# A change to a kernel

A Trainium2 kernel in raw Bass. Each change is traced through the code before it is run; then its result is given, and at the end why.

## The inputs

From the reference program:

~~~python
D_MODEL = 1024
BATCH = 1
SEQ = 1024
DEPTH = 1
CHUNK = 64
EPS = 1e-6
GDN_HEADS = 8
GDN_DK = 64
GDN_DV = 64
CONV_K = 4
GDN_QK = GDN_HEADS * GDN_DK
GDN_V = GDN_HEADS * GDN_DV
GDN_CONV_W = 2 * GDN_QK + GDN_V
FOX_HEADS = 8
FOX_DH = 64
FOX_W = FOX_HEADS * FOX_DH
Q_BLOCK = 128
N_BRANCH = 2
SPLIT_SIZES = (GDN_CONV_W, GDN_V, GDN_HEADS, GDN_HEADS,
               FOX_W, FOX_W, FOX_W, FOX_W, FOX_HEADS,
               N_BRANCH * D_MODEL)
D_IN = sum(SPLIT_SIZES)
kernel_name = "hybrid_gdn_fox_gated_merge"
_drawn_inputs = setup_inputs
def setup_inputs(seed: int = 0) -> dict:
    key = jax.random.key(seed)
    ks = jax.random.split(key, 20)
    f32 = jnp.float32
    nrm = lambda k, shape, scale: jax.random.normal(k, shape, f32) * scale
    gain = lambda k, shape: 1.0 + 0.02 * jax.random.normal(k, shape, f32)
    dt = jnp.exp(jax.random.uniform(ks[5], (DEPTH, GDN_HEADS), f32,
                                    math_log(0.001), math_log(0.1)))
    return {
        'x': jax.random.normal(ks[0], (BATCH, SEQ, D_MODEL), f32),
        'norm_w': gain(ks[1], (DEPTH, D_MODEL)),
        'w_in': nrm(ks[2], (DEPTH, D_MODEL, D_IN), D_MODEL ** -0.5),
        'gate_b': nrm(ks[3], (DEPTH, N_BRANCH * D_MODEL), 0.02),
        'conv_w': nrm(ks[4], (DEPTH, CONV_K, GDN_CONV_W), CONV_K ** -0.5),
        'a_log': jnp.log(jax.random.uniform(ks[6], (DEPTH, GDN_HEADS), f32, 1.0, 16.0)),
        'dt_bias': dt + jnp.log(-jnp.expm1(-dt)),
        'gdn_norm_w': gain(ks[7], (DEPTH, GDN_DV)),
        'f_bias': 2.0 + 0.1 * jax.random.normal(ks[8], (DEPTH, FOX_HEADS), f32),
        'fox_qn_w': gain(ks[9], (DEPTH, FOX_DH)),
        'fox_kn_w': gain(ks[10], (DEPTH, FOX_DH)),
        'fox_on_w': gain(ks[11], (DEPTH, FOX_DH)),
        'w_up_gdn': nrm(ks[12], (DEPTH, GDN_V, D_MODEL), GDN_V ** -0.5),
        'w_up_fox': nrm(ks[13], (DEPTH, FOX_W, D_MODEL), FOX_W ** -0.5),
        'w_out': nrm(ks[14], (DEPTH, D_MODEL, D_MODEL), D_MODEL ** -0.5),
        'final_norm_w': gain(ks[15], (D_MODEL,)),
    }
def setup_inputs(seed=0):
    import zlib
    import numpy as np
    out = dict(_drawn_inputs(seed))
    spreads = {}
    factors = {'norm_w': 3.235,
     'gate_b': 8.0,
     'gdn_norm_w': 8.0,
     'f_bias': 3.153,
     'fox_qn_w': 8.0,
     'fox_kn_w': 8.0,
     'fox_on_w': 8.0,
     'final_norm_w': 2.86}
    for name, (base, spread) in spreads.items():
        noise = np.random.default_rng([zlib.crc32(name.encode()), seed]).standard_normal(out[name].shape)
        drawn = base * np.exp(spread * noise) if base else spread * noise
        out[name] = __import__('jax').numpy.asarray(drawn.astype(out[name].dtype))
    for name, factor in factors.items():
        out[name] = (out[name] * factor).astype(out[name].dtype)
    return out
~~~

## The kernel

This version passes the check below. Parts that the changes do not touch are left out, as marked.

~~~python
from contextlib import ExitStack
import concourse.bass as bass
from concourse import mybir
F32 = mybir.dt.float32
F32R = mybir.dt.float32r
I32 = mybir.dt.int32
ALU = mybir.AluOpType
ACT = mybir.ActivationFunctionType
ds = bass.ds
P = 128
HALF = 512
EPS = 1e-6
# ... lines 13 to 19 stand in the diff
    H = a_log.shape[1]
    KT = D // P
    NT = S // P
    PAIRS = H // 2
    CONV = conv_w.shape[1]
# ... lines 25 to 29 left out
    COL_FOX = COL_A + H
    COL_F = COL_FOX + 4 * HW
    COL_GATE = COL_F + H
# ... lines 33 to 38 stand in the diff
    rows_dram = nc.dram_tensor("rows_scratch", [3, H, S], F32, kind="Internal").ap()
    y_dram = nc.dram_tensor("y_scratch", [PAIRS * P, S], F32, kind="Internal").ap()
    m_dram = nc.dram_tensor("m_scratch", [D, S], F32, kind="Internal").ap()
    fox_dram = nc.dram_tensor("fox_scratch", [N_FOX * P, S], F32, kind="Internal").ap()
    ctx = ExitStack()
    with ctx:
        def sem(name):
            return ctx.enter_context(nc.semaphore(name))
        def sb(name, shape, dt=F32, where=ctx):
            return where.enter_context(nc.sbuf_tensor(name, shape, dt))
        pj = ctx.enter_context(nc.psum_tensor("pj", [P, 2, HALF], F32))
        pa = ctx.enter_context(nc.psum_tensor("pa", [P, 2, HALF], F32))
        pb = ctx.enter_context(nc.psum_tensor("pb", [P, 2, HALF], F32))
# ... lines 52 to 57 left out
        ident = sb("ident", [P, P])
# ... lines 59 to 66 left out
        lnb_tok, g_tok, c_tok, b_tok, bg_tok, kt_tok = (toks[:, n] for n in range(6))
# ... lines 68 to 75 left out
        def alone(eng):
            eng.sem_inc(passed, 1)
# ... lines 78 to 83 left out
        def split_hi(act, m, m2, slot):
            act.wait_ge(w_loaded[slot], loads_of(m2, slot))
            if not (isinstance(m, int) and m < 2):
                act.wait_ge(pj_done, 2 * (m - 1))
            nc.scalar.activation(w_hi[:, slot], w_raw[:, slot], ACT.Copy).then_inc(w_hi_done, 1)
        def split_lo(dve, m, slot):
            dve.wait_ge(w_hi_done, m + 1)
            nc.vector.tensor_tensor(w_lo[:, slot], w_raw[:, slot], w_hi[:, slot].bitcast(F32),
                                    ALU.subtract).then_inc(w_ready, 1)
# ... lines 93 to 104 left out
        def project_up(pe, q, slot, half, k, y_hi, y_lo, o, up_hi, up_lo):
# ... lines 106 to 109 left out
            cols = slice(HALF * half, HALF * half + HALF)
            nc.tensor.matmul(o, up_hi[:, slot, k], y_hi[:, k, cols], start=(k == 0), stop=False)
            nc.tensor.matmul(o, up_hi[:, slot, k], y_lo[:, k, cols], start=False, stop=False)
            last = nc.tensor.matmul(o, up_lo[:, slot, k], y_hi[:, k, cols], start=False, stop=(k == PAIRS - 1))
            if k == PAIRS - 1:
                last.then_inc(up_done, 1)
# ... lines 116 to 122 stand in the diff
        zg = sb("zg", [P, PAIRS, S], where=outer)
        st = outer.enter_context(ExitStack())
        xc = sb("xc", [P, CONV - 1 + S], where=st)
# ... lines 126 to 136 left out
        levf = sb("levf", [P, len(LEVELS) + 1, P], where=st)
        masks = sem("masks")
        masks_done = sem("masks_done")
# ... lines 140 to 166 left out
        with nc.Block() as block:
# ... lines 168 to 196 left out
            def _(pool):
                made = [0]
                def link(ins):
                    made[0] += 1
                    ins.then_inc(masks, 1)
                    pool.wait_ge(masks, made[0])
# ... lines 203 to 219 left out
                def same_block(dst, b):
                    v = dst.rearrange("p (n b) -> p n b", b=b)
                    link(nc.gpsimd.memset(dst, 1.0))
                    link(nc.gpsimd.affine_select(v, v, pattern=[[-b, P // b], [0, b]], base=0,
                                                 channel_multiplier=1, compare_op=ALU.is_ge, fill=0.0))
                    link(nc.gpsimd.affine_select(v, v, pattern=[[b, P // b], [0, b]], base=b - 1,
                                                 channel_multiplier=-1, compare_op=ALU.is_ge, fill=0.0))
                same_block(sbm[:, 0], 1)
                for n, b in enumerate((1,) + LEVELS):
                    small, large = sbm[:, n % 2], sbm[:, (n + 1) % 2]
                    same_block(large, 2 * b)
                    link(nc.gpsimd.tensor_tensor(levf[:, n], large, small, ALU.subtract))
                    link(nc.gpsimd.affine_select(levf[:, n], levf[:, n], pattern=[[1, P]], base=0,
# ... lines 233 to 239 stand in the diff
                act.sem_inc(pj_free, 2)
                act.dma_start(nw_bc, norm_w[0, :].partition_broadcast(P)).then_inc(nw_loaded, 16)
                act.wait_ge(vec_step, 1)
                for dst, src in ((gdn_nw[0:DH], gdn_norm_w), (gdn_nw[DH:P], gdn_norm_w),
# ... lines 244 to 248 left out
                    act.dma_start(dst, src[0].rearrange("(p o) -> p o", o=1)).then_inc(consts_loaded, 16)
                act.wait_ge(vec_step, 2)
                with act.Fori(0, NT // 2) as i:
                    for j in range(2):
# ... lines 253 to 257 left out
                        nc.scalar.activation(stat[:, j:j + 1], stat[:, j:j + 1], ACT.Ln, bias=eps_t,
                                             scale=1.0 / D).then_inc(rstd_step, 1)
                        act.wait_ge(rstd_step, 6 * i + 3 * j + 2)
                        nc.scalar.activation(stat[:, j:j + 1], stat[:, j:j + 1], ACT.Exp,
                                             scale=-0.5).then_inc(rstd_step, 1)
                    for j in range(2):
                        for b in range(2):
                            act.wait_ge(x_turned, 4 * i + 2 * j + b + 1)
                            nc.scalar.activation(h_hi[:, 4 * b:4 * b + 4, ds((2 * i + j) * P, P)],
                                                 pa[:, b].rearrange("p (k c) -> p k c", c=P),
                                                 ACT.Copy).then_inc(h_hi_done, 1)
# ... lines 269 to 271 left out
                nc.scalar.activation(coef, alog_raw, ACT.Exp).then_inc(alog_exp, 1)
                act.wait_ge(vec_step, 10)
                for half in range(2):
                    act.wait_ge(pj_done, half + 1)
                    nc.scalar.activation(u_row[:, HALF * half:HALF * half + HALF], pj[:, half], ACT.Identity,
                                         bias=bias_s, scale=sgn).then_inc(pj_free, 1)
# ... lines 278 to 280 left out
                nc.scalar.activation(e_row, e_row, ACT.Exp, scale=-1.0).then_inc(row_act, 1)
                act.wait_ge(row_act, 2)
                nc.scalar.activation(e_row, e_row, ACT.Ln, bias=1.0).then_inc(row_act, 1)
                def sigmoid_act(n):
# ... lines 285 to 287 left out
                    nc.scalar.activation(ebuf[:, :], ebuf[:, :], ACT.Exp, scale=-1.0).then_inc(exp_done, 1)
                def take_qkv(n, slot, m2, split=True):
                    act.wait_ge(conv_step, CONV * (n - 1))
                    for half in range(2):
                        act.wait_ge(pj_done, 2 * n + half + 1)
                        nc.scalar.activation(xc[:, CONV - 1 + HALF * half:CONV - 1 + HALF * half + HALF],
                                             pj[:, half], ACT.Copy).then_inc(pj_free, 1)
# ... lines 295 to 297 left out
                    nc.scalar.activation(ebuf[:, :], qkv[:, ds(n - 1, 1)].rearrange("p a s -> p (a s)"),
                                         ACT.Exp, scale=-1.0).then_inc(exp_done, 1)
                    sigmoid_act(n)
                def take_z(n, slot, m2):
                    act.wait_ge(silu_step, 2 * (n - 1))
                    for half in range(2):
                        act.wait_ge(pj_done, 2 * n + half + 1)
                        nc.scalar.activation(xc[:, CONV - 1 + HALF * half:CONV - 1 + HALF * half + HALF],
                                             pj[:, half], ACT.Copy).then_inc(pj_free, 1)
                    split_hi(act, n + 1, m2, 1 - slot)
                    act.wait_ge(pj_free, 2 * n + 4)
                    nc.scalar.activation(ebuf[:, :], xc[:, CONV - 1:], ACT.Exp, scale=-1.0).then_inc(exp_done, 1)
# ... lines 310 to 314 left out
                def norms(j):
# ... lines 316 to 320 left out
                    nc.scalar.activation(rst[:, :], rst[:, :], ACT.Exp, scale=-0.5).then_inc(norm_act, 1)
# ... lines 322 to 331 left out
                nc.scalar.activation(b_tok, lnb_tok, ACT.Exp).then_inc(tok_act, 1)
                nc.scalar.activation(bg_tok, bg_tok, ACT.Exp).then_inc(tok_act, 1)
                act.wait_ge(tok_dve, 6)
                nc.scalar.activation(kt_tok, kt_tok, ACT.Exp).then_inc(tok_act, 1)
                nc.scalar.activation(gl[:, :, :], pc[:, 0, 0:2 * NT * H].rearrange("p (c n) -> p c n", c=2),
                                     ACT.Exp).then_inc(tok_act, 1)
# ... lines 338 to 343 left out
            def _(dve):
# ... lines 345 to 378 left out
                nc.vector.tensor_scalar(coef, coef, -1.0, None, ALU.mult).then_inc(vec_step, 1)
                nc.vector.tensor_scalar(fox_nw["q"], fox_nw["q"], -(DH ** -0.5), None, ALU.mult).then_inc(vec_step, 1)
                dve.wait_ge(vec_step, 10)
                dve.wait_ge(row_act, 3)
                nc.vector.scalar_tensor_tensor(sp_row, u_row, 0.0, e_row, ALU.max, ALU.add).then_inc(row_dve, 1)
                dve.wait_ge(row_dve, 1)
                nc.vector.tensor_scalar(sp_row, sp_row, coef, None, ALU.mult).then_inc(row_dve, 1)
                dve.wait_ge(row_dve, 2)
                nc.vector.tensor_tensor_scan(crow[:, :], keep_row, sp_row, 0.0, ALU.mult,
                                             ALU.add).then_inc(row_dve, 1)
# ... lines 389 to 391 left out
                nc.vector.tensor_tensor(rb_row[32:64], rb_row[32:64], crow[32:64], ALU.add).then_inc(row_dve, 2)
                def conv(n, slot):
# ... lines 394 to 396 left out
                    for d in range(CONV):
                        tap = cst[:, ds((CONV - 1 - d) * QKV_T + n - 1, 1)]
                        src = xc[:, CONV - 1 - d:CONV - 1 - d + S]
                        if d == 0:
                            nc.vector.tensor_scalar(y, src, tap, None, ALU.mult).then_inc(conv_step, 1)
                        else:
                            dve.wait_ge(conv_step, CONV * (n - 1) + d)
                            nc.vector.scalar_tensor_tensor(y, src, tap, y, ALU.mult, ALU.add).then_inc(conv_step, 1)
                    sigmoid(n)
                    nc.vector.tensor_tensor(y, y, ebuf[:, :], ALU.mult).then_inc(silu_step, 1)
                def sigmoid(n):
                    dve.wait_ge(exp_done, 3 * (n - 1) + 1)
                    nc.vector.tensor_scalar(ebuf[:, :], ebuf[:, :], LN_MAX, 1.0, ALU.min, ALU.add).then_inc(silu_step, 1)
                    dve.wait_ge(exp_done, 3 * n)
                def normed(j):
                    dve.wait_ge(norm_act, 2 * j + 2)
                    t = qkv[:, ds(j, 1)].rearrange("p a s -> p (a s)")
                    nc.vector.tensor_tensor(t, t, rst[:, :], ALU.mult).then_inc(qk_normed, 1)
# ... lines 415 to 426 left out
                nc.vector.tensor_tensor(bg_tok, lnb_tok, g_tok, ALU.add).then_inc(tok_dve, 1)
# ... lines 428 to 432 left out
                with dve.Fori(0, PAIRS // 2) as i:
                    for j in range(2):
# ... lines 435 to 437 left out
                        nc.vector.scalar_tensor_tensor(zg[:, ds(2 * i + j, 1)].rearrange("p a s -> p (a s)"),
                                                       xc[:, CONV - 1:], gdn_nw, ebuf[:, :],
                                                       ALU.mult, ALU.mult).then_inc(silu_step, 1)
                        normed(2 * i + j + PAIRS)
            @block.tensor
            def _(pe):
                pe.wait_ge(masks_done, 1)
                pe.wait_ge(rows_zeroed, 1)
                pe.wait_ge(consts_loaded, 16 * 13)
                nc.tensor.transpose(pc[:, 1, 0:P], rows_in[:, :], ident[:, :]).then_inc(cst_turned, 1)
# ... lines 448 to 495 left out
        st = outer.enter_context(ExitStack())
        rbm = sb("rbm", [P, H, P], where=st)
# ... lines 498 to 503 stand in the diff
        vfix = sb("vfix", [P, PAIRS, P], where=st)
        qg = sb("qg", [P, PAIRS, P], where=st)
        kbg = sb("kbg", [P, H, DH], where=st)
        ktail = sb("ktail", [P, H, DH], where=st)
        vb = sb("vb", [P, H, DH], where=st)
# ... lines 509 to 513 left out
        oq = xsb[:, 0:4]
        osq = xsb[:, 4:8]
        ors = xsb[:, 0:4]
        o_t = wu[:, :, :].rearrange("p (a b) d -> p a (b d)", b=2)
        rb_loaded = sem("rb_loaded")
        gb_loaded = sem("gb_loaded")
        tile_copied = sem("tile_copied")
        rb_pool = sem("rb_pool")
        gb_pool = sem("gb_pool")
        eg_done = sem("eg_done")
        decay_done = sem("decay_done")
        kv_turned = sem("kv_turned")
        kv_scaled = sem("kv_scaled")
        qg_done = sem("qg_done")
        kk_mm = sem("kk_mm")
# ... lines 529 to 535 stand in the diff
        rr_mm = sem("rr_mm")
        kw_mm = sem("kw_mm")
        kw_out = sem("kw_out")
# ... lines 539 to 546 left out
        o_step = sem("o_step")
        osq_done = sem("osq_done")
        ossq_mm = sem("ossq_mm")
# ... lines 550 to 556 stand in the diff
            return GRP * (h % 2) + h // 2
        def per_head(rows, t):
            return rows.rearrange("p t h -> p (t h)")[:, ds(t * H, H)].unsqueeze(2)
        with nc.Block() as block:
# ... lines 561 to 567 stand in the diff
                    alone(sp)
                    sp.dma_start(gbm[:, :, :], rows_dram[0, :, ds(t * P, P)].partition_broadcast(P)).then_inc(gb_loaded, 16)
                    load_w(sp, N2 + 2 + 2 * t, last_col, 1)
# ... lines 571 to 574 left out
            def _(pool):
                def by_parity(buf):
                    return buf[:, :, :].rearrange("p (b a) c -> p b a c", b=2)
                with pool.Fori(0, NT) as t:
                    tok_by_parity = g_tok.rearrange("p t h -> p (t h)")[:, ds(t * H, H)].rearrange(
                        "p (a b) -> p b a", b=2).unsqueeze(3).broadcast_to([P, 2, GRP, P])
                    pool.wait_ge(qk_mm, 2 * t)
                    pool.wait_ge(qg_done, 2 * t)
                    for n, dst in ((1, kfix), (2, vfix), (0, qfix)):
                        nc.gpsimd.tensor_copy(dst[:, :, :], qkv[:, PAIRS * n:PAIRS * (n + 1), ds(t * P, P)]).then_inc(tile_copied, 1)
# ... lines 585 to 588 left out
                    nc.gpsimd.tensor_tensor(rbm[:, :, :], rbm[:, :, :],
                                            mask_m[:, :].unsqueeze(1).broadcast_to([P, H, P]), ALU.add).then_inc(rb_pool, 1)
                    pool.wait_ge(eg_done, t + 1)
# ... lines 592 to 595 left out
                    nc.gpsimd.tensor_tensor(gbm[:, :, :], gbm[:, :, :],
                                            mask_a[:, :].unsqueeze(1).broadcast_to([P, H, P]), ALU.add).then_inc(gb_pool, 1)
            @block.scalar
            def _(act):
                def take_fox(n, slot, j, t, half):
                    act.wait_ge(pj_done, 2 * n + half + 1)
                    act.wait_ge(fox_stored[half], 32 * t + 16 * j)
                    nc.scalar.activation(fst[:, half], pj[:, half], ACT.Copy).then_inc(pj_free, 1)
                    act.wait_ge(pj_free, 2 * n + half + 3)
                    act.dma_start(fox_dram[ds((2 * t + j) * P, P), HALF * half:HALF * half + HALF],
# ... lines 606 to 631 stand in the diff
                    nc.scalar.activation(wu[:, :, :], pc[:, 1].rearrange("p (h d) -> p h d", d=DH), ACT.Copy).then_inc(kw_out, 1)
                    act.wait_ge(qs_mm, 2 * t + 2)
# ... lines 634 to 640 stand in the diff
                                         scale=1.0 / DH).then_inc(ors_done, 1)
                    act.wait_ge(ors_done, 2 * t + 1)
                    nc.scalar.activation(ors, ors, ACT.Exp, scale=-0.5).then_inc(ors_done, 1)
                    take_fox(n0 + 1, 0, 1, t, 1)
                for half in range(2):
                    act.wait_ge(fox_stored[half], 16 * N_FOX)
            @block.vector
            def _(dve):
# ... lines 649 to 655 stand in the diff
                    nc.vector.tensor_tensor(kbg[:, :, :], k_tok, per_head(bg_tok, t).broadcast_to([P, H, DH]),
# ... lines 657 to 680 stand in the diff
                        rows = slice(DH * parity, DH * parity + DH)
# ... lines 682 to 703 stand in the diff
                        rows = slice(DH * c, DH * c + DH)
                        dve.wait_ge(ks_mm, 2 * t + c + 1)
                        nc.vector.tensor_tensor(u[rows], wu[rows], pa[rows, 0].rearrange("p (h d) -> p h d", d=DH),
                                                ALU.subtract).then_inc(u_done, 1)
                        dve.wait_ge(qs_mm, 2 * t + c + 1)
                        for parity in range(2):
                            rows = slice(DH * parity, DH * parity + DH)
                            block_ = state[rows, :, DH * parity:DH * parity + DH]
                            decay = gl[rows, c, ds(t * H + parity, PAIRS, 2)].unsqueeze(2).broadcast_to([DH, PAIRS, DH])
                            nc.vector.tensor_tensor(block_, block_, decay, ALU.mult).then_inc(s_step, 1)
                        dve.wait_ge(su_mm, 2 * t + c + 1)
                        dve.wait_ge(s_step, 8 * t + 4 * c + 2)
                        for parity in range(2):
                            rows = slice(DH * parity, DH * parity + DH)
                            block_ = state[rows, :, DH * parity:DH * parity + DH]
                            new = pa[rows, 1].rearrange("p (a e) -> p a e", e=P)[:, :, DH * parity:DH * parity + DH]
                            nc.vector.tensor_tensor(block_, block_, new, ALU.add).then_inc(s_step, 1)
# ... lines 721 to 730 stand in the diff
            def _(pe):
                pe.wait_ge(state_zero, 1)
                with pe.Fori(0, NT) as t:
                    n0 = 2 * t + N2
                    done = [0]
                    def fill(count):
                        for _ in range(count):
                            tile, rest = divmod(done[0], 2 * KT)
                            project(pe, n0 + tile, 1 - tile, rest // KT, rest % KT)
                            done[0] += 1
                    pe.wait_ge(tile_copied, 3 * t + 1)
                    pe.wait_ge(ors_done, 2 * t)
                    for p in range(PAIRS):
                        last = nc.tensor.transpose(pc[:, 0, P * p:P * p + P], kfix[:, p], ident[:, :])
                    last.then_inc(kv_turned, 1)
                    pe.wait_ge(tile_copied, 3 * t + 2)
                    for p in range(PAIRS):
                        last = nc.tensor.transpose(pc[:, 1, P * p:P * p + P], vfix[:, p], ident[:, :])
# ... lines 749 to 755 stand in the diff
                            last = nc.tensor.matmul(pa[:, g, P * p:P * p + P], kfix[rows, p], kfix[rows, p],
                                                    start=True, stop=True)
# ... lines 758 to 760 left out
                    for p in range(PAIRS):
                        for g in range(2):
                            rows = slice(DH * g, DH * g + DH)
                            last = nc.tensor.matmul(pb[:, g, P * p:P * p + P], kfix[rows, p], qfix[rows, p],
# ... lines 765 to 789 stand in the diff
                                                start=True, stop=True)
                    last.then_inc(kw_mm, 1)
# ... lines 792 to 798 stand in the diff
                        pe.wait_ge(s_step, 8 * t + 4 * c)
                        for p in range(PAIRS):
                            last = nc.tensor.matmul(pa[rows, 0, P * p:P * p + P], kct[:, p, DH * c:DH * c + DH],
                                                    state[:, p], start=True, stop=True)
                        last.then_inc(ks_mm, 1)
                        pe.wait_ge(qg_done, 2 * t + 2)
                        for p in range(PAIRS):
                            last = nc.tensor.matmul(pb[:, 0, P * p + DH * c:P * p + DH * c + DH], state[:, p],
                                                    qg[:, p, DH * c:DH * c + DH], start=True, stop=True)
                        last.then_inc(qs_mm, 1)
                        fill(1)
# ... lines 810 to 832 left out
        st = ctx.enter_context(ExitStack())
# ... lines 834 to 844 left out
        v_tok = sb("v_tok", [P, NT, P], where=st)
# ... lines 846 to 897 left out
        def split_up_hi(act, p, slot):
            act.wait_ge(up_loaded[slot], 16 * p + 16)
            act.wait_ge(up_done, 4 * p)
            nc.scalar.activation(up_hi[:, slot], up_raw[:, slot], ACT.Copy).then_inc(up_hi_done, 1)
# ... lines 902 to 905 left out
        def gate_exp(act, u, gate_col, psum, dst):
            act.wait_ge(pj_done, u + 1)
            alone(act)
            nc.scalar.activation(dst, psum, ACT.Exp, bias=ngb[:, ds(gate_col, 1)], scale=-1.0).then_inc(pj_free, 1)
        with nc.Block() as block:
            @block.sync
            def _(sp):
# ... lines 913 to 919 left out
                def step(p, more):
                    n0 = 2 * p + N3
# ... lines 922 to 944 left out
            def _(pool):
                pool.wait_ge(ya_ready, 1)
                with pool.Fori(0, PAIRS) as p:
                    for hh in range(2):
# ... lines 949 to 951 left out
                        for b in range(NT):
# ... lines 953 to 959 left out
                            nc.gpsimd.affine_select(dmat[:, w - P:w], dmat[:, w - P:w], pattern=[[-1, P]], base=0,
                                                    channel_multiplier=1, compare_op=ALU.is_ge,
                                                    fill=-NEG).then_inc(d_step, 1)
            @block.scalar
            def _(act):
# ... lines 965 to 972 left out
                def step(p, more):
                    n0 = 2 * p + N3
# ... lines 975 to 1025 left out
                    for i in range(ITEMS):
# ... lines 1027 to 1031 left out
                        nc.scalar.activation(pbuf[:, i % 2, 0:w], pbuf[:, i % 2, 0:w], ACT.Exp, bias=row4[:, i % 2, 0:1],
                                             scale=-1.0, accum_out=row4[:, i % 2, 1:2]).then_inc(p_exp, 1)
# ... lines 1034 to 1076 left out
            def _(dve):
# ... lines 1078 to 1082 left out
                with dve.Fori(0, PAIRS) as p:
                    n0 = 2 * p + N3
# ... lines 1085 to 1166 left out
            def _(pe):
                pe.wait_ge(ya_ready, 1)
                with pe.Fori(0, PAIRS) as p:
                    n0 = 2 * p + N3
                    done = [0]
                    def fill(count):
                        for _ in range(count):
                            unit, k = divmod(done[0], KT + PAIRS)
                            tile, half = divmod(unit, 2)
                            if k < KT:
                                project(pe, n0 + tile, 1 - tile, half, k, banks=1)
                            else:
                                project_up(pe, 2 * p + tile, tile, half, k - KT, ya_hi, ya_lo, pj[:, 1],
                                           up_hi, up_lo)
                            done[0] += 1
# ... lines 1182 to 1253 left out
        st = ctx.enter_context(ExitStack())
# ... lines 1255 to 1276 left out
        with nc.Block() as block:
# ... lines 1278 to 1292 left out
            def _(act):
# ... lines 1294 to 1296 left out
                def step(i, more):
# ... lines 1298 to 1301 left out
                    for j in range(2):
# ... lines 1303 to 1305 left out
                        for half in range(2):
# ... lines 1307 to 1310 left out
                            nc.scalar.activation(gates[:, half], pj[:, half], ACT.Exp, bias=ngb[:, ds(2 * i + j + KT, 1)],
                                                 scale=-1.0).then_inc(pj_free, 1)
# ... lines 1313 to 1366 left out
        st = ctx.enter_context(ExitStack())
# ... lines 1368 to 1385 left out
        with nc.Block() as block:
# ... lines 1387 to 1398 left out
            def _(act):
# ... lines 1400 to 1403 left out
                for t in range(NT):
# ... lines 1405 to 1413 left out
                    nc.scalar.activation(fstat[:, s:s + 1], fstat[:, s:s + 1], ACT.Ln, bias=eps_t,
                                         scale=1.0 / D).then_inc(fsq2_done, 1)
# ... lines 1416 to 1486 left out
~~~

## The check

Each version is built for the chip and then run in the instruction-level simulator with its race detector on. The run must end, and the outputs must be finite and agree with the reference within bounds. A version can fail by a data race, a semaphore race, a deadlock, NaN or inf, wrong values, a read of memory that it has not written, or a refusal by the build. The simulator fills memory that was never written with NaN and refuses most reads of bytes that still belong to an earlier tile.

## Change 1, to the kernel above

~~~diff
--- before.py
+++ after.py
@@ -13,7 +13,8 @@
 NEG = -1e30
 LN_MAX = 1e18
 DH = 64
-LEVELS = (2, 4, 8, 16, 32)
+B = 32
+LEVELS = (2, 4, 8, 16, B)
 def program(nc, x, norm_w, w_in, gate_b, conv_w, a_log, dt_bias, gdn_norm_w, f_bias,
             fox_qn_w, fox_kn_w, fox_on_w, w_up_gdn, w_up_fox, w_out, final_norm_w, out, dbg=None):
     _, S, D = x.shape
@@ -33,6 +34,7 @@
     QKV_T = QKV // P
     N_GDN = QKV_T + PAIRS
     N_FOX = 4 * PAIRS
+    NL = len(LEVELS)
     assert S == 2 * HALF and NT == 8 and KT == 8 and PAIRS == 4 and QKV_T == 12
     w_view = w_in[0].rearrange("(k p) n -> p k n", p=P)
     up_view = [w_up_gdn[0].rearrange("(k p) n -> p k n", p=P), w_up_fox[0].rearrange("(k p) n -> p k n", p=P)]
@@ -116,7 +118,11 @@
         mask_m = sb("mask_m", [P, P])
         mask_a = sb("mask_a", [P, P])
         neg_m1 = sb("neg_m1", [P, P])
-        lev = sb("lev", [P, len(LEVELS), P], I32)
+        lev = sb("lev", [P, P], I32)
+        lev_c = sb("lev_c", [P, NL - 1, B], I32)
+        ident_c = sb("ident_c", [P, B])
+        blk_b = sb("blk_b", [P, P])
+        neg_blk_b = sb("neg_blk_b", [P, P])
         gl = sb("gl", [P, 2, NT * H])
         outer = ctx.enter_context(ExitStack())
         qkv = sb("qkv", [P, QKV_T, S], where=outer)
@@ -233,7 +239,12 @@
                                                  channel_multiplier=-1, compare_op=ALU.is_gt, fill=0.0))
                 same_block(blk_ones[:, :], DH)
                 link(nc.gpsimd.tensor_scalar(neg_m1[:, :], levf[:, 0], -1.0, None, ALU.mult))
-                nc.gpsimd.tensor_copy(lev[:, :, :], levf[:, 1:len(LEVELS) + 1]).then_inc(masks_done, 1)
+                same_block(blk_b[:, :], B)
+                link(nc.gpsimd.tensor_scalar(neg_blk_b[:, :], blk_b[:, :], -1.0, None, ALU.mult))
+                for r in range(0, P, B):
+                    link(nc.gpsimd.tensor_copy(lev_c[r:r + B], levf[r:r + B, 1:NL, r:r + B]))
+                    link(nc.gpsimd.tensor_copy(ident_c[r:r + B], ident[r:r + B, r:r + B]))
+                nc.gpsimd.tensor_copy(lev[:, :], levf[:, NL]).then_inc(masks_done, 1)
             @block.scalar
             def _(act):
                 nc.scalar.preload_act_table_set("natural_log_exp_and_others")
@@ -498,6 +509,8 @@
         gbm = sb("gbm", [P, H, P], where=st)
         rt = sb("rt", [P, H, P], where=st)
         tt = sb("tt", [P, H, P], where=st)
+        rc = sb("rc", [P, H, B], where=st)
+        tc = sb("tc", [P, H, B], where=st)
         xsb = sb("xsb", [P, H, P], where=st)
         kfix = sb("kfix", [P, PAIRS, P], where=st)
         qfix = sb("qfix", [P, PAIRS, P], where=st)
@@ -529,7 +542,13 @@
         qk_mm = sem("qk_mm")
         m_done = sem("m_done")
         a_done = sem("a_done")
-        r_step = sem("r_step")
+        o_sum = sem("o_sum")
+        blocks_done = sem("blocks_done")
+        rc_step = sem("rc_step")
+        tc_done = sem("tc_done")
+        x_spread = sem("x_spread")
+        rt_spread = sem("rt_spread")
+        r_done = sem("r_done")
         t_done = sem("t_done")
         mt_mm = sem("mt_mm")
         mt_out = sem("mt_out")
@@ -550,7 +569,6 @@
         ors_done = sem("ors_done")
         fox_out = sem("fox_out")
         fox_stored = [sem("fox_stored0"), sem("fox_stored1")]
-        NL = len(LEVELS)
         N2 = N_GDN + 1
         GRP = H // 2
         def place(h):
@@ -561,7 +579,7 @@
             @block.sync
             def _(sp):
                 def step(t, last_col):
-                    sp.wait_ge(mt_mm, 2 * NL * t)
+                    sp.wait_ge(mt_mm, (NL + 1) * t)
                     sp.dma_start(rbm[:, :, :], rows_dram[1, :, ds(t * P, P)].partition_broadcast(P)).then_inc(rb_loaded, 16)
                     load_w(sp, N2 + 1 + 2 * t, COL_FOX + P + 2 * P * t, 0)
                     sp.wait_ge(au_mm, 1 * t)
@@ -606,26 +624,21 @@
                                   fst[:, half]).then_inc(fox_stored[half], 16)
                 with act.Fori(0, NT) as t:
                     n0 = 2 * t + N2
-                    split_hi(act, n0 + 1, t + (N2 + 1) // 2, 0)
-                    act.wait_ge(gb_loaded, 16 * t + 16)
-                    act.wait_ge(o_step, 3 * t)
-                    nc.scalar.activation(xsb[:, :, :], gbm[:, :, :], ACT.Exp).then_inc(eg_done, 1)
                     act.wait_ge(rb_pool, 2 * t + 2)
                     nc.scalar.activation(rbm[:, :, :], rbm[:, :, :], ACT.Exp).then_inc(decay_done, 1)
+                    act.wait_ge(gb_loaded, 16 * t + 16)
+                    act.wait_ge(o_step, 2 * t)
+                    nc.scalar.activation(xsb[:, :, :], gbm[:, :, :], ACT.Exp).then_inc(eg_done, 1)
+                    split_hi(act, n0 + 1, t + (N2 + 1) // 2, 0)
                     act.wait_ge(gb_pool, 2 * t + 2)
                     nc.scalar.activation(gbm[:, :, :], gbm[:, :, :], ACT.Exp).then_inc(decay_done, 1)
-                    act.wait_ge(qg_done, 2 * t + 2)
-                    for l in range(NL):
-                        for g in range(2):
-                            act.wait_ge(mt_mm, 2 * NL * t + 2 * l + g + 1)
-                            act.wait_ge(rr_mm, 2 * NL * t + 2 * l + g - 1 if l else 2 * NL * t)
-                            nc.scalar.activation(xsb[:, GRP * g:GRP * g + GRP], pa[:, g].rearrange("p (h c) -> p h c", c=P),
-                                                 ACT.Copy, scale=-1.0).then_inc(mt_out, 1)
-                        if l == 1:
-                            take_fox(n0, 1, 0, t, 0)
-                        if l == NL - 1:
-                            take_fox(n0, 1, 0, t, 1)
-                            split_hi(act, n0 + 2, t + (N2 + 1) // 2, 1)
+                    take_fox(n0, 1, 0, t, 0)
+                    for g in range(2):
+                        act.wait_ge(mt_mm, (NL + 1) * t + NL + g)
+                        nc.scalar.activation(xsb[:, GRP * g:GRP * g + GRP], pa[:, g].rearrange("p (h c) -> p h c", c=P),
+                                             ACT.Copy, scale=-1.0).then_inc(mt_out, 1)
+                    take_fox(n0, 1, 0, t, 1)
+                    split_hi(act, n0 + 2, t + (N2 + 1) // 2, 1)
                     act.wait_ge(kw_mm, 2 * t + 1)
                     nc.scalar.activation(kct[:, :, :], pc[:, 0].rearrange("p (a c) -> p a c", c=P), ACT.Copy).then_inc(kw_out, 1)
                     act.wait_ge(kw_mm, 2 * t + 2)
@@ -634,7 +647,7 @@
                     nc.scalar.activation(oq, pb[:, 0].rearrange("p (a c) -> p a c", c=P), ACT.Copy,
                                          scale=DH ** -0.5).then_inc(oq_out, 1)
                     take_fox(n0 + 1, 0, 1, t, 0)
-                    act.wait_ge(o_step, 3 * t + 1)
+                    act.wait_ge(o_sum, t + 1)
                     nc.scalar.activation(osq, o_t, ACT.Square).then_inc(osq_done, 1)
                     act.wait_ge(ossq_mm, t + 1)
                     nc.scalar.activation(ors, pc[:, 0].rearrange("p (a c) -> p a c", c=P), ACT.Ln, bias=eps_t,
@@ -649,7 +662,6 @@
                 nc.vector.memset(state[:, :, :], 0.0).then_inc(state_zero, 1)
                 with dve.Fori(0, NT) as t:
                     n0 = 2 * t + N2
-                    split_lo(dve, n0 + 1, 0)
                     k_tok = pc[:, 0].rearrange("p (h d) -> p h d", d=DH)
                     v_tok = pc[:, 1].rearrange("p (h d) -> p h d", d=DH)
                     dve.wait_ge(kv_turned, 2 * t + 1)
@@ -657,24 +669,31 @@
                                             ALU.mult).then_inc(kv_scaled, 1)
                     nc.vector.tensor_tensor(ktail[:, :, :], k_tok, per_head(kt_tok, t).broadcast_to([P, H, DH]),
                                             ALU.mult).then_inc(kv_scaled, 1)
-                    dve.wait_ge(kv_turned, 2 * t + 2)
-                    nc.vector.tensor_tensor(vb[:, :, :], v_tok, per_head(b_tok, t).broadcast_to([P, H, DH]),
-                                            ALU.mult).then_inc(kv_scaled, 1)
                     dve.wait_ge(decay_done, 2 * t + 1)
                     for g in range(2):
                         hs = slice(GRP * g, GRP * g + GRP)
                         dve.wait_ge(kk_mm, 2 * t + g + 1)
                         nc.vector.tensor_tensor(rbm[:, hs], pa[:, g].rearrange("p (h c) -> p h c", c=P), rbm[:, hs],
                                                 ALU.mult).then_inc(m_done, 1)
-                        dve.wait_ge(m_done, 2 * t + g + 1)
-                        r0 = 14 * t + 2 * g
-                        nc.vector.tensor_tensor(rt[:, hs], rbm[:, hs], neg_m1[:, :].unsqueeze(1).broadcast_to([P, GRP, P]),
-                                                ALU.mult).then_inc(r_step, 1)
-                        dve.wait_ge(r_step, r0 + 1)
-                        nc.vector.tensor_tensor(rt[:, hs], rt[:, hs], ident[:, :].unsqueeze(1).broadcast_to([P, GRP, P]),
-                                                ALU.add).then_inc(r_step, 1)
-                        dve.wait_ge(r_step, r0 + 2)
-                        nc.vector.transpose(tt[:, hs], rt[:, hs]).then_inc(t_done, 1)
+                    dve.wait_ge(m_done, 2 * t + 2)
+                    for r in range(0, P, B):
+                        last = nc.vector.tensor_tensor(rc[r:r + B], rbm[r:r + B, :, r:r + B],
+                                                       neg_m1[r:r + B, r:r + B].unsqueeze(1).broadcast_to([B, H, B]),
+                                                       ALU.mult)
+                    last.then_inc(rc_step, 1)
+                    nc.vector.tensor_tensor(tt[:, :, :], rbm[:, :, :], blk_b[:, :].unsqueeze(1).broadcast_to([P, H, P]),
+                                            ALU.mult).then_inc(blocks_done, 1)
+                    dve.wait_ge(rc_step, (NL + 1) * t + 1)
+                    nc.vector.tensor_tensor(rc[:, :, :], rc[:, :, :], ident_c[:, :].unsqueeze(1).broadcast_to([P, H, B]),
+                                            ALU.add).then_inc(rc_step, 1)
+                    dve.wait_ge(rc_step, (NL + 1) * t + 2)
+                    nc.vector.transpose(tc[:, :, :], rc[:, :, :]).then_inc(tc_done, 1)
+                    dve.wait_ge(decay_done, 2 * t + 2)
+                    for g in range(2):
+                        hs = slice(GRP * g, GRP * g + GRP)
+                        dve.wait_ge(qk_mm, 2 * t + g + 1)
+                        nc.vector.tensor_tensor(gbm[:, hs], pb[:, g].rearrange("p (h c) -> p h c", c=P), gbm[:, hs],
+                                                ALU.mult).then_inc(a_done, 1)
                     dve.wait_ge(eg_done, t + 1)
                     dve.wait_ge(tile_copied, 3 * t + 3)
                     for parity in range(2):
@@ -682,22 +701,42 @@
                         nc.vector.tensor_tensor(qg[rows], qfix[rows],
                                                 xsb[rows, GRP * parity:GRP * parity + GRP],
                                                 ALU.mult).then_inc(qg_done, 1)
-                    dve.wait_ge(decay_done, 2 * t + 2)
+                    def spread(dst, src, heads, blocks):
+                        return nc.vector.tensor_tensor(
+                            dst.rearrange("p h (n c) -> p h n c", c=B), src.unsqueeze(2).broadcast_to([P, heads, P // B, B]),
+                            blocks[:, :].rearrange("p (n c) -> p n c", c=B).unsqueeze(1).broadcast_to([P, heads, P // B, B]),
+                            ALU.mult)
+                    for l in range(NL - 1):
+                        if l == 0:
+                            dve.wait_ge(qg_done, 2 * t + 2)
+                        dve.wait_ge(mt_mm, (NL + 1) * t + l + 1)
+                        spread(xsb[:, :, :], pa[:, 0, 0:H * B].rearrange("p (h c) -> p h c", c=B), H, neg_blk_b).then_inc(x_spread, 1)
+                        if l == 0:
+                            dve.wait_ge(kv_turned, 2 * t + 2)
+                            nc.vector.tensor_tensor(vb[:, :, :], v_tok, per_head(b_tok, t).broadcast_to([P, H, DH]),
+                                                    ALU.mult).then_inc(kv_scaled, 1)
+                            split_lo(dve, n0 + 1, 0)
+                        dve.wait_ge(rr_mm, (NL + 1) * t + l + 1)
+                        alone(dve)
+                        nc.vector.copy_predicated(rc[:, :, :], lev_c[:, l].unsqueeze(1).broadcast_to([P, H, B]),
+                                                  pb[:, 0, 0:H * B].rearrange("p (h c) -> p h c", c=B)).then_inc(rc_step, 1)
+                        dve.wait_ge(rc_step, (NL + 1) * t + l + 3)
+                        nc.vector.transpose(tc[:, :, :], rc[:, :, :]).then_inc(tc_done, 1)
+                    dve.wait_ge(tc_done, NL * t + NL)
+                    dve.wait_ge(rc_step, (NL + 1) * t + NL + 1)
                     for g in range(2):
                         hs = slice(GRP * g, GRP * g + GRP)
-                        dve.wait_ge(qk_mm, 2 * t + g + 1)
-                        nc.vector.tensor_tensor(gbm[:, hs], pb[:, g].rearrange("p (h c) -> p h c", c=P), gbm[:, hs],
-                                                ALU.mult).then_inc(a_done, 1)
-                    for l in range(NL):
-                        for g in range(2):
-                            hs = slice(GRP * g, GRP * g + GRP)
-                            dve.wait_ge(rr_mm, 2 * NL * t + 2 * l + g + 1)
-                            alone(dve)
-                            nc.vector.copy_predicated(rt[:, hs], lev[:, l].unsqueeze(1).broadcast_to([P, GRP, P]),
-                                                      pb[:, g].rearrange("p (h c) -> p h c", c=P)).then_inc(r_step, 1)
-                            if l < NL - 1:
-                                dve.wait_ge(r_step, 14 * t + 5 + 2 * l + g)
-                                nc.vector.transpose(tt[:, hs], rt[:, hs]).then_inc(t_done, 1)
+                        spread(tt[:, hs], tc[:, hs], GRP, blk_b).then_inc(t_done, 1)
+                    for g in range(2):
+                        hs = slice(GRP * g, GRP * g + GRP)
+                        spread(rt[:, hs], rc[:, hs], GRP, blk_b).then_inc(rt_spread, 1)
+                    dve.wait_ge(rt_spread, 2 * t + 2)
+                    for g in range(2):
+                        hs = slice(GRP * g, GRP * g + GRP)
+                        dve.wait_ge(rr_mm, (NL + 1) * t + NL + g)
+                        alone(dve)
+                        nc.vector.copy_predicated(rt[:, hs], lev[:, :].unsqueeze(1).broadcast_to([P, GRP, P]),
+                                                  pb[:, g].rearrange("p (h c) -> p h c", c=P)).then_inc(r_done, 1)
                     split_lo(dve, n0 + 2, 1)
                     dve.wait_ge(kw_out, 2 * t + 2)
                     for c in range(2):
@@ -721,10 +760,10 @@
                     dve.wait_ge(au_mm, t + 1)
                     dve.wait_ge(oq_out, t + 1)
                     nc.vector.scalar_tensor_tensor(o_t, pb[:, 1].rearrange("p (a c) -> p a c", c=P), DH ** -0.5, oq,
-                                                   ALU.mult, ALU.add).then_inc(o_step, 1)
+                                                   ALU.mult, ALU.add).then_inc(o_sum, 1)
                     dve.wait_ge(ors_done, 2 * t + 2)
                     nc.vector.tensor_tensor(o_t, o_t, ors, ALU.mult).then_inc(o_step, 1)
-                    dve.wait_ge(o_step, 3 * t + 2)
+                    dve.wait_ge(o_step, 2 * t + 1)
                     z_t = zg[:, :, ds(t * P, P)]
                     nc.vector.tensor_tensor(z_t, o_t, z_t, ALU.mult).then_inc(o_step, 1)
             @block.tensor
@@ -749,7 +788,7 @@
                     last.then_inc(kv_turned, 1)
                     fill(2)
                     pe.wait_ge(s_step, 8 * t)
-                    pe.wait_ge(o_step, 3 * t)
+                    pe.wait_ge(o_sum, t)
                     for p in range(PAIRS):
                         for g in range(2):
                             rows = slice(DH * g, DH * g + DH)
@@ -765,25 +804,38 @@
                                                     start=True, stop=True)
                             if p == PAIRS - 1:
                                 last.then_inc(qk_mm, 1)
-                    fill(4)
-                    pe.wait_ge(a_done, 2 * t + 2)
-                    for l in range(NL):
-                        for g in range(2):
-                            pe.wait_ge(t_done, 2 * NL * t + 2 * l + g + 1)
-                            for h in range(GRP * g, GRP * g + GRP):
-                                last = nc.tensor.matmul(pa[:, g, P * (h - GRP * g):P * (h - GRP * g) + P], rbm[:, h],
-                                                        tt[:, h], start=True, stop=True)
-                            last.then_inc(mt_mm, 1)
+                    fill(6)
+                    pe.wait_ge(blocks_done, t + 1)
+                    for l in range(NL - 1):
+                        pe.wait_ge(tc_done, NL * t + l + 1)
+                        for h in range(H):
+                            last = nc.tensor.matmul(pa[:, 0, B * h:B * h + B], tt[:, h], tc[:, h], start=True, stop=True)
+                        last.then_inc(mt_mm, 1)
+                        fill(2)
+                        if l == 0:
+                            pe.wait_ge(a_done, 2 * t + 2)
+                        pe.wait_ge(x_spread, (NL - 1) * t + l + 1)
+                        for h in range(H):
+                            last = nc.tensor.matmul(pb[:, 0, B * h:B * h + B], xsb[:, h], rc[:, h], start=True, stop=True)
+                        last.then_inc(rr_mm, 1)
                         fill(1)
-                        for g in range(2):
-                            pe.wait_ge(mt_out, 2 * NL * t + 2 * l + g + 1)
-                            for h in range(GRP * g, GRP * g + GRP):
-                                last = nc.tensor.matmul(pb[:, g, P * (h - GRP * g):P * (h - GRP * g) + P], xsb[:, h],
-                                                        rt[:, h], start=True, stop=True)
-                            last.then_inc(rr_mm, 1)
-                        fill(2)
+                    for g in range(2):
+                        pe.wait_ge(t_done, 2 * t + g + 1)
+                        for h in range(GRP * g, GRP * g + GRP):
+                            last = nc.tensor.matmul(pa[:, g, P * (h - GRP * g):P * (h - GRP * g) + P], rbm[:, h],
+                                                    tt[:, h], start=True, stop=True)
+                        last.then_inc(mt_mm, 1)
+                    fill(1)
+                    for g in range(2):
+                        pe.wait_ge(mt_out, 2 * t + g + 1)
+                        pe.wait_ge(rt_spread, 2 * t + g + 1)
+                        for h in range(GRP * g, GRP * g + GRP):
+                            last = nc.tensor.matmul(pb[:, g, P * (h - GRP * g):P * (h - GRP * g) + P], xsb[:, h],
+                                                    rt[:, h], start=True, stop=True)
+                        last.then_inc(rr_mm, 1)
+                    fill(1)
                     pe.wait_ge(kv_scaled, 3 * t + 3)
-                    pe.wait_ge(r_step, 14 * t + 14)
+                    pe.wait_ge(r_done, 2 * t + 2)
                     for h in range(H):
                         rows = slice(DH * (h % 2), DH * (h % 2) + DH)
                         last = nc.tensor.matmul(pc[rows, 0, P * (h // 2):P * (h // 2) + P], kbg[:, h], rt[:, place(h)],
@@ -792,7 +844,7 @@
                     for h in range(H):
                         last = nc.tensor.matmul(pc[:, 1, DH * h:DH * h + DH], rt[:, place(h)], vb[:, h], start=True, stop=True)
                     last.then_inc(kw_mm, 1)
-                    fill(2)
+                    fill(1)
                     for c in range(2):
                         rows = slice(DH * c, DH * c + DH)
                         pe.wait_ge(kw_out, 2 * t + 2)
~~~

### Trace

1. Hunks in order.
 - Constants: `B = 32`; `NL` (5) moves up.
 - Constant tiles: `lev` shrinks to [P, P]; `lev_c`, `ident_c`, `blk_b`, `neg_blk_b` are new.
 - GpSimd builds them.
 - `rc`, `tc` [P, H, 32] are new; `r_step` goes and seven semaphores come.
 - SP waits `mt_mm` at `(NL + 1) * t`.
 - ACT: `rbm` exp, `eg`, `split_hi` reordered; `xsb` made by ACT only for the last level; `o_step` drops to two per trip, with `o_sum` beside it.
 - DVE: four compact levels in `rc`/`tc`, then a full level in `rt`/`tt`; `a_done`, `vb`, `split_lo` move.
 - PE: compact products in `pa[:, 0]`, `pb[:, 0]`; fills redistributed.

2. Constants. `levf[:, 0..5]` hold the masks for 1, 2, 4, 8, 16, 32. The old `lev[:, l]` was `levf[:, l + 1]`. `lev_c` takes `levf[r:r + B, 1:NL, r:r + B]`, four levels 2 to 16, shape [32, 4, 32] on both sides; `lev` takes `levf[:, 5]`, the 32 to 64 level. All 128 partitions of `lev_c` and `ident_c` are written by r = 0, 32, 64, 96. Each write is linked and the last copy raises `masks_done`. Where `ident` is first filled is in left-out lines, but PE takes it after `masks_done`.

3. Space. Standing tiles: 512 + 512 + 128 + 512 + 512 against 2560 bytes, a fall of 384. `rc` and `tc` add 1024 each. Growth is 1664 bytes per partition in the middle stage; the total cannot be formed. Semaphores rise by six net.

4. Is the compact algebra the old one? `tt = rbm * blk_b` is block diagonal. `matmul(pa[:, 0, B*h...], tt[:, h], tc[:, h])` sums over k inside one 32-row block, so column c of row i belongs to that row's block. `spread` repeats the 32 columns four times and multiplies by `neg_blk_b`, giving the negated block-diagonal operand. The second product with `rc` stays compact. The DVE transpose works on 32×32 blocks, as the Trainium skill's vector engine page states, so `tc` is each head block of `rc` transposed. Start value is `rbm * neg_m1 + ident_c`, as before. The last level uses full `rbm`, with `tt` and `rt` spread to all 128 columns, zeros outside. Values agree with the old scheme.

5. Operands. `spread` has free dims [heads, 4, 32], with step 0 in one dim of each source: three free dims. It has at most one PSUM input, `pa`. The four `rc` writes start output and both inputs in the same quadrant. `pa[:, 0, 0:256]` is inside one bank. Each compact matmul is `start=True, stop=True`, so clearing bank bits destroys no data of earlier heads. Legal.

6. `rc_step` per trip: 1 + 1 + 4 = 6 = NL + 1. At t = 0 the copies reach 3, 4, 5, 6, matching `l + 3`; the final wait is 6. At t = 3 the base is 18 and the end 24. Only the fourth `rc` product increments, but the vector queue is strict FIFO and the increment is on the last instruction. `tc_done` gives 1 + 4 = 5 = NL; PE uses 1..4 and the final spread waits 5. Both close.

7. `mt_mm`: four compact plus two = 6 per trip; DVE waits 1..4, ACT waits `NL + g` = 5, 6. `rr_mm`: 1..4 and 5, 6. `x_spread` 4, `t_done`, `rt_spread`, `mt_out`, `r_done` 2 each. At t = 7, SP waits 42 = seven trips. The counts fit.

8. Can PE overwrite `pa` or `pb` while DVE reads? Compact `pa[:, 0]` at l = 0 waits `blocks_done`, issued after DVE waited `m_done` 2t + 2, so the kk reads are over. At l + 1, PE has passed `x_spread` for l. `pb[:, 0]` at l = 0 waits `a_done` 2t + 2, covering the qk reads; at l + 1, `tc_done` l + 2 follows the copy of level l through `rc_step`. The final product in `pb[:, 0]` follows `t_done`, after DVE waited `rc_step` 6. No bank overlap.

9. `xsb` has many users. The `eg` exp waits `o_step` 2t, past the last `ors` read. `spread` at l = 0 waits `qg_done` 2t + 2, after `eg` was consumed. Each later spread waits `mt_mm` l + 1, which PE issues after the previous `rr` product. ACT's write waits `mt_mm` 5, after the fourth `rr`; the TensorE page says matmuls complete in program order. Ordered.

10. `tt` is rewritten by the final spread while PE used it as stationary: DVE waited `mt_mm` 4 in the level loop. Next trip's `tt` write follows `rr_mm` 6, behind the last `mt`. `rt` is rewritten after `kw_out` of the earlier trip. `rbm`'s reload waits all six `mt_mm`; DVE's reads of `rbm` precede `blocks_done`. Closed.

11. Does replacing `o_step` 3t by `o_sum` t in PE lose an order? `o_sum` marks the read of `pb[:, 1]`, after `oq_out` for `pb[:, 0]`. `pa` has `s_step` 8t. `wu`/`o_t` is rewritten by ACT only after its own `o_step` 2t wait. Nothing is lost on printed lines.

12. Printed fills: before 2 + 4 + 15 + 2 + 2 = 25; now 2 + 6 + 12 + 1 + 1 + 1 + 2 = 25. Item 16 (tile n0 + 1) comes at l = 2; `split_lo(dve, n0 + 1, 0)` runs at l = 0, needing only `split_hi`, which ACT issues before any product of this trip. Item 16 reuses `pj[:, 0]`; its `take_fox` precedes ACT's `mt_mm` wait and needs item 7, finished before the levels. Item 24 comes at c = 0, after `take_fox(..., 1)` needing item 15. No circle.

13. Moved waits. ACT: `rb_pool`, then `gb_loaded`, `eg`, then `gb_pool`; GpSimd adds `rbm` first and waits `eg_done` for `gbm`, so the order agrees. `decay_done` still counts `rbm` first. `vb` waits `kv_turned` 2t + 2; PE overwrites `pc` only after `kv_scaled` 3t + 3.

14. Weighing: no fault found. The riskiest new access is the repeated reuse of `pb[:, 0]`, closed by `pe.wait_ge(tc_done, NL * t + l + 1)` with `a_done` at l = 0. What stays open is the space total and the left-out users of `o_step`. The forecast is a pass.

Verdict before the run: it passes the check (chance of passing: 83 in 100).

### Result

The version passed the check.

## Why change 1 passed

A near version failed with a data race:

~~~text
RaceCondition: Single-core race (core 0)
WRITE(xsb) without proper synchronization with prior op READ(xsb) which is DVE instruction #168, but this WRITE is only synchronized with DVE instructions through #165.
Prior Instruction I-2075 : DVE TensorTensor wait:S[tile_copied]>=R[DVE_tmp_2072] out=[dt.float32@qg_set:[[512, 64], [1, 512]]] in=[dt.float32@qfix_set:[[512, 64], [1, 512]], dt.float32@xsb_set:[[1024, 64], [1, 512]]] op=AluOpType.mult  update:S[qg_done]++1
[cut]
~~~

From that version to this one:

~~~diff
--- before.py
+++ after.py
@@ -708,4 +708,6 @@
                             ALU.mult)
                     for l in range(NL - 1):
+                        if l == 0:
+                            dve.wait_ge(qg_done, 2 * t + 2)
                         dve.wait_ge(mt_mm, (NL + 1) * t + l + 1)
                         spread(xsb[:, :, :], pa[:, 0, 0:H * B].rearrange("p (h c) -> p h c", c=B), H, neg_blk_b).then_inc(x_spread, 1)
@@ -722,4 +724,5 @@
                         nc.vector.transpose(tc[:, :, :], rc[:, :, :]).then_inc(tc_done, 1)
                     dve.wait_ge(tc_done, NL * t + NL)
+                    dve.wait_ge(rc_step, (NL + 1) * t + NL + 1)
                     for g in range(2):
                         hs = slice(GRP * g, GRP * g + GRP)
~~~

The easiest place to break is `xsb`. ACT fills it with the `eg` exponentials, DVE reads it in the two `qg` multiplies, and DVE's first `spread` (l = 0) then overwrites it. The other wait before that write, `dve.wait_ge(mt_mm, (NL + 1) * t + l + 1)`, reaches back only to the first `tc` transpose: PE's first compact product waits `blocks_done` and `tc_done`, both raised before the `qg` multiplies. Issue order between these DVE instructions is not accepted as completion.

The near version lacked `dve.wait_ge(qg_done, 2 * t + 2)` under `if l == 0:`. It also lacked the `rc_step` wait after the `tc_done` wait; that one repeats the value already waited for before the last `tc` transpose and does not bear on `xsb`. Its message names the read as DVE #168, a `qg` multiply waiting on `tile_copied`, and says the write is ordered only through #165. In program order the transpose is three instructions before the first `qg` multiply, so #165 is likely that transpose. The printed part of the message does not name the writer; it is likely the first `spread`. With the added `qg_done` line, both `qg` reads are complete before the write. That this same-engine overwrite needs a wait is inferred from the message and the repair that passed.

Later trips round the level loop need no such line. Their `mt_mm` wait follows PE's previous `rr` product, and the Trainium skill's tensor engine page says matmuls complete in program order.

On a chip. No chip run of this version is shown, and a pass in the simulator leaves that open.

The trace in hindsight. The forecast was right. Step 9 decided it: it names the `xsb` overwrite and quotes `qg_done` 2t + 2 as the closing wait. Step 14 ranks the reuse of `pb[:, 0]` as riskiest, while the near run broke on `xsb`; that is a ranking, and the lines it cites do hold.

Step 12 is false in "which ACT issues before any product of this trip". The printed kk and qk products do not wait for `split_hi`, and even the first compact product needs, of ACT's work in this trip, only the `rbm` exponential, issued earlier. The true fact is that ACT issues `split_hi` before its own `mt_mm` waits. The printed fill counts recount to 25 and 25, with item 16 at l = 2.

Step 12 also rests on the left-out body of `project`. The pass settles the open space total and the other `o_step` users for this check.

To carry over. When a buffer gains a new writer on the engine that last read it, trace which instruction the writer's semaphore wait actually reaches back to, and require it, or an explicit drain, to cover that read.
